# A change to a kernel

A Trainium2 kernel in raw Bass. Each change is traced through the code before it is run; then its result is given, and at the end why.

## The inputs

From the reference program:

~~~python
D_MODEL = 1024
BATCH = 1
SEQ = 256
DEPTH = 2
PLE_DIM = 256
D_FF = 2816
D_RNN = D_MODEL
RNN_BLOCKS = 16
RNN_BW = D_RNN // RNN_BLOCKS
CONV_W = 4
RG_C = 8.0
N_HEADS = 8
HEAD_DIM = 128
D_ATTN = N_HEADS * HEAD_DIM
Q_BLOCK = 128
N_IN = 2 * D_RNN + 3 * D_ATTN + N_HEADS + 2 * D_MODEL
EPS = 1e-6
GRID_W = 64
CTX_LEN = 256
CONV_WIDTH = 31
CONV_PAD = (CONV_WIDTH - 1) // 2
N_Q_HEADS = 16
N_KV_HEADS = 4
HEAD_DIM_2 = 64
WINDOW = 128
BLOCK = 128
ROPE_BASE = 10000.0
NORM_EPS = 1e-6
N_MOD = 9
N_CONV_LAYERS = (DEPTH + 1) // 2
N_ATTN_LAYERS = DEPTH // 2
Q_DIM = N_Q_HEADS * HEAD_DIM_2
KV_DIM = N_KV_HEADS * HEAD_DIM_2
_drawn_inputs = setup_inputs
def setup_inputs(seed=0):
    out = dict(first_inputs(seed))
    for name, value in second_inputs(seed + 1).items():
        if name != "x":
            out[name + "_2"] = value
    return out
def setup_inputs(seed=0):
    import zlib
    import numpy as np
    out = dict(_drawn_inputs(seed))
    spreads = {}
    factors = {'merge_b': 8.0,
     'rg_ba': 24.613,
     'rg_bx': 8.0,
     'q_norm': 5.802,
     'k_norm': 6.455,
     'ple_norm': 4.62,
     'ple_b_gate': 8.0,
     'conv_pw1_b_2': 8.0,
     'conv_dw_b_2': 5.441,
     'conv_ln_g_2': 2.688,
     'conv_ln_b_2': 7.131,
     'conv_pw2_b_2': 4.57,
     'attn_sink_2': 8.0}
    for name, (base, spread) in spreads.items():
        noise = np.random.default_rng([zlib.crc32(name.encode()), seed]).standard_normal(out[name].shape)
        drawn = base * np.exp(spread * noise) if base else spread * noise
        out[name] = __import__('jax').numpy.asarray(drawn.astype(out[name].dtype))
    for name, factor in factors.items():
        out[name] = (out[name] * factor).astype(out[name].dtype)
    return out
~~~

## The kernel

This version passes the check below. Parts that the changes do not touch are left out, as marked.

~~~python
import numpy as np
import concourse.bass as bass
from concourse import mybir
F32 = mybir.dt.float32
F32R = mybir.dt.float32r
ALU = mybir.AluOpType
ACT = mybir.ActivationFunctionType
AX_X = mybir.AxisListType.X
P = 128
T = 256
D = 1024
C = D // P
# ... lines 13 to 21 left out
PAIRS = QH // 2
STEPS = 2 * PAIRS
# ... lines 24 to 165 left out
def build(nc, A, out):
# ... lines 167 to 175 left out
    with ctx:
# ... lines 177 to 227 left out
        MOD = sb("MOD", [P, DEPTH, N_MOD * C, 2])
        cs = sb("cs", [P, C, 32 + 2 * (BATCH - 1)])
        tiny = sb("tiny", [P, 64])
        gain0 = sb("gain0", [P, C])
        S1 = sb("S1", [P, 3, C, 2])
        G1 = sb("G1", [P, 3, C, 2])
        rqk = sb("rqk", [P, T])
        picks = sb("picks", [P, P], F32R)
        both_picks = sb("both_picks", [P, HEADS], F32R)
        eps, fb = half[:, R_LAYER:R_LAYER + 2], cur[0:HEADS, R_LAYER:R_LAYER + 2]
        assert off[0] <= nc.sbuf_usable_end, (off[0], nc.sbuf_usable_end)
        ident, low, up = (co[:, a:a + P] for a in (CO_IDENT, CO_LOW, CO_UP))
        prow = Gb[:].rearrange("p c t -> p (c t)")[:, 0:PAR_TILES * P].rearrange("p (n f) -> p n f", f=P)
        xtok = Qb[:].rearrange("p c t -> p (c t)").rearrange("p (n d) -> p n d", n=2)
        ctok = Kb[:].rearrange("p c t -> p (c t)").rearrange("p (n d) -> p n d", n=2)
        ptok = Vb[:, :, 0:PLE]
        conv_sq = Gb[:].rearrange("p c t -> p (c t)")[:, 0:4 * T].rearrange("p (n f) -> p n f", f=2 * T)
        par_taps = par[:, 3:5, :].rearrange("p n f -> p (n f)")
        scaled = Gb[:].rearrange("p c t -> p (c t)").rearrange("p (n f) -> p n f", f=2 * T)
        otok = Gb[:].rearrange("p c t -> p (c t)").rearrange("p (n d) -> p n d", n=2)
        upad = Vb[:].rearrange("p n d -> p (n d)")[:, 0:4 * (T + 2 * PAD)].rearrange(
            "p (b s t) -> p b s t", b=2, s=2)
        kraw = Gb[:].rearrange("p c t -> p (c t)")[:, 0:1024].rearrange("p (n t) -> p n t", n=2)
        sums_of = [b.rearrange("p c t -> p (c t)").rearrange("p (m s n) -> p m s n", m=BATCH, s=2) for b in (QK[:, 0], QK[:, 1])]
        kdup = Kb[:].rearrange("p c t -> p (c t)").rearrange("p (n t) -> p n t", n=KVH)
        v2 = Vb[:].rearrange("p n d -> p (n d)")[:, 0:4 * 256].rearrange("p (n d) -> p n d", n=4)
        probs2 = ((Pp[:, 0, :], Pp[:, 1, :]), (Ss[:], Rr[:]))
        probsT2 = (Tt[:], Gb[:].rearrange("p c t -> p (c t)")[:, 1024:2048].rearrange("p (n t) -> p n t", n=2))
        sinks = tiny[:, 16:32]
        fz, fe, fa, fsq, facc = (forget[0:HEADS, i, :] for i in range(5))
        dneg = tt_r[:, :, 384:512]
        dhigh, dlow = dneg[0:HEADS], dneg[32:32 + HEADS]
        scores = Tt[:, 0, 0:384]
        probsT = Tt[:, 1, 0:384]
        ps = ctx.enter_context(nc.psum_tensor("ps", [P, 8, 512], F32))
        def sem(name):
            return ctx.enter_context(nc.semaphore(name))
        raw_full = [sem(f"raw_full{i}") for i in range(4)]
        hi_done, lo_done, mm_done = sem("hi_done"), sem("lo_done"), sem("mm_done")
        banks_free = [sem(f"banks_free{i}") for i in range(2)]
        par_in, tok_in, small_in = sem("par_in"), sem("tok_in"), sem("small_in")
        zeroed, ones_there, turned, turned_out = sem("zeroed"), sem("ones_there"), sem("turned"), sem("turned_out")
        eps_there, lam_in, lam_exp, c_tanh, c_there, cs_zeroed = (
            sem(n) for n in ("eps_there", "lam_in", "lam_exp", "c_tanh", "c_there", "cs_zeroed"))
        sqa_done, sqm_done = sem("sqa_done"), sem("sqm_done")
        gain_in, uh_done, u_there, r_there, a_done, ple_tanh = (
            sem(n) for n in ("gain_in", "uh_done", "u_there", "r_there", "a_done", "ple_tanh"))
        rs_done, rb_done = sem("rs_done"), sem("rb_done")
        sq_done, ss_done, std_done, hp_done, hh_done, h_done = (
            sem(n) for n in ("sq_done", "ss_done", "std_done", "hp_done", "hh_done", "h_done"))
        mixp_done, mixh_done = sem("mixp_done"), sem("mixh_done")
        x_normed, final_done = sem("x_normed"), sem("final_done")
        tanh_done, fh_done, f_done = sem("tanh_done"), sem("fh_done"), sem("f_done")
        cur_there, wgate_in, wf_in, rg_mm, rg_tanh, la_done, rg_exp, keep_done, root_done = (
            sem(n) for n in ("cur_there", "wgate_in", "wf_in", "rg_mm", "rg_tanh", "la_done", "rg_exp",
                             "keep_done", "root_done"))
        gelu_sq, gelu_arg, gelu_tanh = sem("gelu_sq"), sem("gelu_arg"), sem("gelu_tanh")
        qk_sq, qk_ss, qk_std = sem("qk_sq"), sem("qk_ss"), sem("qk_std")
        f_mm, f_in, f_abs = sem("f_mm"), sem("f_in"), sem("f_abs")
        y_done, yh_done, ya_done = sem("y_done"), sem("yh_done"), sem("ya_done")
        wfh_done, wfs_there, low_there, rq_there, dneg_there, bc_done, qkn_done, s_done, nmax_done, exp_done, pn_done, tr_done, pt_done, pv_done, oh_done, \
            o_done = (sem(n) for n in ("wfh_done", "wfs_there", "low_there", "rq_there", "dneg_there", "bc_done", "qkn_done", "s_done", "nmax_done", "exp_done",
                                       "pn_done", "tr_done", "pt_done", "pv_done", "oh_done", "o_done"))
        r_done = sem("r_done")
        mp_done, mh_done, m_done = sem("mp_done"), sem("mh_done"), sem("m_done")
        p_in, p_turned, pth_done, p_there = (
            sem(n) for n in ("p_in", "p_turned", "pth_done", "p_there"))
        mod_added = sem("mod_added")
        mod_mm, mod_copied, mod_turned, mod_kept, ro_in = (
            sem(n) for n in ("mod_mm", "mod_copied", "mod_turned", "mod_kept", "ro_in"))
        u_done, taps4_mm, blocks_there, dw_mm = (sem(n) for n in ("u_done", "taps4_mm", "blocks_there", "dw_mm"))
        shifted_in = [sem(f"shifted_in{i}") for i in range(2)]
        shifted_in_act = [sem(f"shifted_in_act{i}") for i in range(2)]
        cv_done, mu_mm, cen_done, csq_done, var_mm, mean_there, var_there, mb_done, cstd_done, z_done, zt_done, zp_done, zh_done, z_there = (
            sem(n) for n in ("cv_done", "mu_mm", "cen_done", "csq_done", "var_mm", "mean_there", "var_there", "mb_done", "cstd_done",
# ... lines 303 to 309 stand in the diff
        out_mm, out_copied, stored = sem("out_mm"), sem("out_copied"), sem("stored")
        def bank(u, t, n=512):
            return ps[:, 2 * u.par + t, 0:n]
        def pair(u):
            return ps[:, 2 * u.par:2 * u.par + 2, 0:T]
        def two(ap):
            return ap.rearrange("p (s n) -> p s n", s=2)
        def rot_bank(i):
            return (4, 5, 4, 6, 7)[i]
        def twice(ap):
            return ap.rearrange("p (s n) -> p s n", s=1).to_broadcast([P, 2, ap.shape[1]])
        def conv_bank(j):
            return 0 if j == C - 1 else 4 + j % 2
        def number(norm):
            return norm + 2 if isinstance(norm, int) and norm > 10 else norm + 1
        def tile_of(w, t, kc_n=C):
            return w[:, 0:kc_n, P * t:P * t + P]
        def sums_at(b):
            return sums_of[list(SPREAD).index(b) % 2]
        def squares_of(i, n, roomy=False, on_pe=False):
            if n == T:
                return Tt[:, i % 2 if on_pe else min(i, 1), :].rearrange("p (s t n) -> p s t n", s=1, t=2)
            if roomy and i in (1, 2):
                return Gb[:, 4 * (i - 1):4 * i, :].rearrange("p (s t) n -> p s t n", s=2)
            return (Pp if i == 0 else Tt)[:].rearrange("p s (t n) -> p s t n", t=2)
        def quarter(ap, g, n):
            return ap[:, g // 2, P * (g % 2):P * (g % 2) + P] if n > T else ap[:, 0, T // 4 * g:T // 4 * (g + 1)]
        def groups_of(k):
            for g in range(3):
                order = FULL_GROUP if g < 2 else LAST_GROUP
                yield g, [(kind, i, Unit(k + len(FULL_GROUP) * g + j)) for j, (kind, i) in enumerate(order)]
        def unscaled(norm):
            return (Hh, Hl) if norm % 4 == 3 else (Fh, Fl)
        def inverse_root(norm):
            return Rr[:, T:2 * T] if norm % 4 == 3 else Ss[:, T:2 * T]
        def gain_of(norm):
            if norm == 0:
                return lambda kc: gain0[:, kc:kc + 1]
            r = (R_FFN1, R_MIX, R_FFN2, R_PLE)[norm % 4]
            return lambda kc: par[:, norm // 4, r + kc:r + kc + 1]
        def head_row(what, h):
            return 32 * (2 * what + h % 2) + h // 2
        mod_rows = Rr[:, T:2 * T]
        block = ctx.enter_context(nc.Block())
        @block.sync
        def _(sp):
            sp.dma_start(co[:], A["co"]).then_inc(tok_in, 16)
            sp.dma_start(xtok, A["x"][0].rearrange("(n p) d -> p n d", p=P)).then_inc(tok_in, 16)
            def row(tile, r, src):
                n = src.shape[0]
                sp.dma_start(prow[r:r + n, tile, :], src).then_inc(par_in, 16)
            def rows_of_layers(tile, r, src):
                n = src.shape[0]
                sp.dma_start(prow[r:r + n, tile:tile + DEPTH, :], src).then_inc(par_in, 16)
            with nc.allow_non_contiguous_dma(reason="a column of gains"):
                sp.dma_start(gain0[:], A["ffn1_norm"][0].rearrange("(c p) -> p c", p=P)).then_inc(gain_in, 16)
            def load_params():
                for r, name in ((R_FFN1, "ffn1_norm"), (R_MIX, "mix_norm"), (R_MERGE, "merge_b"), (R_CONVB, "conv_b"),
                                (R_BA, "rg_ba"), (R_BX, "rg_bx"), (R_LAM, "rg_lambda"), (R_FFN2, "ffn2_norm"),
                                (R_PLE, "ple_norm"), (R_PLEB, "ple_b_gate"), (R_QN, "q_norm"), (R_KN, "k_norm")):
                    rows_of_layers(0, r, A[name].rearrange("l (c p) -> c l p", p=P))
                rows_of_layers(0, R_CONV, A["conv_w"].rearrange("l k (c p) -> (k c) l p", p=P))
                for r, src in ((R_FINAL, A["final_norm"]), (R_PW1B, A["conv_pw1_b_2"][0]), (R_DWB, A["conv_dw_b_2"][0]),
                               (R_LNG, A["conv_ln_g_2"][0]), (R_LNB, A["conv_ln_b_2"][0]), (R_PW2B, A["conv_pw2_b_2"][0]),
                               (R_FING, A["final_g_2"]), (R_C, A["c_2"][0]), (R_CCTX, A["c_ctx_2"])):
                    row(2, r, src.rearrange("(c p) -> c p", p=P))
                row(2, R_NORM, A["norm_g_2"].rearrange("l n (c p) -> (l n c) p", p=P))
                row(3, 0, A["conv_dw_w_2"][0, 0:16].rearrange("k (c p) -> (k c) p", p=P))
                row(4, 0, A["conv_dw_w_2"][0, 16:TAPS].rearrange("k (c p) -> (k c) p", p=P))
                rows_of_layers(5, 0, A["ada_b_2"].rearrange("l (c p) -> c l p", p=P))
                with nc.allow_non_contiguous_dma(reason="sixteen values"):
                    sp.dma_start(fb, A["f_b"].rearrange("l h -> h l")).then_inc(small_in, 16)
                sp.dma_start(tiny[0:1, 48:64], A["attn_sink_2"]).then_inc(small_in, 16)
            def wait_for_slot(u):
                if u.raw < 4:
# ... lines 385 to 431 left out
                sp.wait_ge(rg_mm, l * C + 1)
                for g, name in enumerate(("rg_wa", "rg_wx")):
                    blocks = A[name][l].rearrange("(j e) c d -> e c j d", e=2)
                    for e in range(2):
                        sl = slice(RNN_BW * e, RNN_BW * (e + 1))
                        sp.dma_start(wgate[sl, g, :, sl], blocks[e]).then_inc(wgate_in, 16)
                sp.wait_ge(f_mm, l + 1)
                with nc.allow_non_contiguous_dma(reason="eight columns"):
                    sp.dma_start(wf[:], A["w_in"][l].rearrange("(c p) n -> p c n", p=P)[:, :, 5 * D:5 * D + HEADS]) \
                        .then_inc(wf_in, 16)
                w_in = A["w_in"][l]
                k = l * K_LAYER + K_MIX
                for m in range(M_QK):
                    if m in M_GA:
                        col = 5 * D + HEADS + 256 * M_GA.index(m)
                    elif m in M_RX:
                        col = 256 * M_RX.index(m)
                    else:
                        col = D + 256 * M_RG.index(m)
                    load_cols(Unit(k + m), w_in, col)
                for i in range(8):
                    load_cols(Unit(k + M_QK + i), w_in, 2 * D + (i % 2) * D + 256 * (i // 2))
                for j in range(4):
                    load_cols(Unit(k + M_V + j), w_in, 4 * D + 256 * j)
                for j in range(4):
                    load_cols(Unit(k + M_GB + j), w_in, 6 * D + HEADS + 256 * j)
                for j in range(4):
                    load_cols(Unit(k + M_RNN + j), A["w_rnn_out"][l], 256 * j)
                for j in range(4):
                    load_cols(Unit(k + M_ATT + j), A["w_attn_out"][l], 256 * j)
                for j in range(4):
                    load_cols(Unit(k + M_WO + j), A["w_o"][l], 256 * j)
                sp.wait_ge(pv_done, l * HEADS + HEADS)
                sp.dma_start(ptok, A["p"][l, 0].rearrange("(n p) d -> p n d", p=P)).then_inc(p_in, 16)
                load_ffn(l * K_LAYER + K_FFN2, A["ffn2_w_in"][l], A["ffn2_w_out"][l])
                k = l * K_LAYER + K_PLE
                for j in range(4):
                    load_cols(Unit(k + 2 * j), A["ple_w_gate"][l], 256 * j)
                    load_cols(Unit(k + 2 * j + 1), A["ple_w_proj"][l], 256 * j, PLE // P)
            sp.wait_ge(rg_mm, DEPTH * C + 1)
            sp.dma_start(ro[:], A["ro"]).then_inc(ro_in, 16)
            sp.wait_ge(s_done, DEPTH * HEADS)
            sp.dma_start(ctok, A["ctx_2"][0].rearrange("(n p) d -> p n d", p=P)).then_inc(tok_in, 16)
            load_ffn(K_SECOND, A["ffn1_wi_2"][0], A["ffn1_wo_2"][0])
            pw1 = A["conv_pw1_w_2"][0].rearrange("(c p) (h n) -> p c h n", p=P, h=2)
            pw2 = A["conv_pw2_w_2"][0]
            def spread_taps(j):
                sp.wait_ge(u_done, j + 1)
                if j >= 2:
                    sp.wait_ge(dw_mm, j - 1)
                for g in range(2):
                    for r in range(QUAD):
                        sp.dma_start(shifted[32 * r:32 * r + 32, j % 2, g, :, :],
                                     upad[32 * g:32 * g + 32, j % 2, :, r:r + SHIFTED]).then_inc(shifted_in[j % 2], 16)
            for j in range(C):
                if j >= 6:
                    spread_taps(j - 6)
                load_pair(Unit(K2_CONV + j), pw1[:, :, :, P * j:P * j + P])
            spread_taps(2)
            load_cols(Unit(K2_PW2), pw2, 0, before_member=lambda m: spread_taps(3 + m))
            spread_taps(7)
            for j in range(1, 4):
                load_cols(Unit(K2_PW2 + j), pw2, 256 * j)
            load_ffn(K2_FFN2, A["ffn2_wi_2"][0], A["ffn2_wo_2"][0])
            load_ffn(K2_L1, A["ffn1_wi_2"][1], A["ffn1_wo_2"][1])
            for i, j in enumerate((4, 5, 0, 1, 2, 3)):
                load_cols(Unit(K2_KV + i), A["attn_w_qkv_2"][0], 256 * j)
            for j in range(4):
                load_cols(Unit(K2_WO + j), A["attn_w_o_2"][0], 256 * j)
            load_ffn(K2_FFN4, A["ffn2_wi_2"][1], A["ffn2_wo_2"][1])
            for n in range(2):
                sp.wait_ge(out_copied, 2 * (n + 1))
                sp.dma_start(out[0, n * P:(n + 1) * P, :], otok[:, n, :]).then_inc(stored, 16)
            sp.wait_ge(stored, 32)
        @block.gpsimd
# ... lines 507 to 512 stand in the diff
            pe.sem_inc(rg_mm, 1)
            pe.sem_inc(f_mm, 1)
            def keep_busy(b, n):
                for _ in range(n):
                    nc.tensor.matmul(ps[:, b, 0:P], ident, ident, start=True, stop=True)
            def out_of(u, t, n):
                return bank(u, t, n) if n == T else two(bank(u, t))
            def linear(u, xh, xl, n, kc_n=C, ready=None, tiles=(0, 1), together=True, between={}):
                def products(kc, t):
                    w = slice(P * t, P * t + P)
                    o = out_of(u, t, n)
                    nc.tensor.matmul(o, wh[:, u.par, kc, w], xh(kc), start=(kc == 0), stop=False)
                    nc.tensor.matmul(o, wh[:, u.par, kc, w], xl(kc), start=False, stop=False)
                    return nc.tensor.matmul(o, wl[:, u.par, kc, w], xh(kc), start=False, stop=(kc == kc_n - 1))
                if ready is not None and len(tiles) == 2 and together:
                    pe.wait_ge(lo_done, u.lo_done(1))
                    pe.wait_ge(banks_free[u.par], u.banks_free())
                    for kc in range(kc_n):
                        if kc in between:
                            between[kc]()
                        ready(kc)
                        for t in tiles:
                            mm = products(kc, t)
                            if kc == kc_n - 1:
                                mm.then_inc(mm_done, 1)
                    return
                for t in tiles:
                    pe.wait_ge(lo_done, u.lo_done(t))
                    if t == 0:
                        pe.wait_ge(banks_free[u.par], u.banks_free())
                    for kc in range(kc_n):
                        if t * C + kc in between:
                            between[t * C + kc]()
                        if ready is not None and t == 0:
                            ready(kc)
                        mm = products(kc, t)
                    mm.then_inc(mm_done, 1)
            def part(buf, n, s=0):
                if n == T:
                    return lambda kc: buf[:, s, kc, :]
                return lambda kc: buf[:, 0:2, kc, :]
            def h_ready(norm):
                return lambda kc: pe.wait_ge(h_done, norm * C + (kc + 1))
            def sum_rows(b, ap, n, start, stop):
                for g in range(4):
                    mm = nc.tensor.matmul(ps[32 * g:32 * g + 32, b, 0:n // 4], ones[:, 0:32], quarter(ap, g, n),
                                          start=start, stop=stop)
                return mm
            def sums(norm, last, n):
                if last:
                    pe.wait_ge(sq_done, norm * 4 + 4)
                else:
                    pe.wait_ge(sqa_done, 2 * (norm - 4 * DEPTH - 1) + 2)
                for t in range(2):
                    mm = sum_rows(4, squares_of(3 if last else 0, n)[:, :, t], n, not last and t == 0, last and t == 1)
                if last:
                    mm.then_inc(ss_done, 1)
            def sum_squares(norm, i):
                pe.wait_ge(sq_done, norm * 4 + (i + 1))
                for t in range(2):
                    mm = sum_rows(4, squares_of(i, T, on_pe=True)[:, :, t], T, i == 0 and t == 0, i == 3 and t == 1)
                mm.then_inc(ss_done if i == 3 else sqm_done, 1)
            def spread_roots(b, count, n):
                pe.wait_ge(rs_done, count)
                for g in range(4):
                    one_row = ident[:, 32 * g:32 * g + 1].to_broadcast([P, P])
                    mm = nc.tensor.matmul(ps[:, b, n // 4 * g:n // 4 * (g + 1)], one_row, Rr[:, 0:n // 4], start=True,
                                          stop=True)
                mm.then_inc(rb_done, 1)
            def modulation(b, ms):
                for m in ms:
                    u = ModUnit(b, m)
                    if m == 0:
                        if b == 0:
                            pe.wait_ge(c_there, 1)
# ... lines 588 to 697 left out
            def turn_params():
# ... lines 699 to 704 left out
                nc.tensor.matmul(ps[:, 7, 0:QH], ones[0:1, :], tiny[0:1, 48:64], start=True, stop=True) \
# ... lines 706 to 925 left out
                if j >= 1:
                    depthwise(j - 1)
                if j >= 4:
                    moments(j - 4)
            pe.wait_ge(cv_done, C - 2)
            modulation(BATCH_AT[K2_PW2], (0, 1, 2))
            moments(C - 4)
            moments(C - 3)
            depthwise(C - 1)
            moments(C - 2)
            moments(C - 1)
            modulation(BATCH_AT[K2_PW2], (3,))
            pe.wait_ge(var_there, 1)
            for g in range(4):
                one_row = ident[:, 32 * g:32 * g + 1].to_broadcast([P, P])
                mm = nc.tensor.matmul(ps[:, 6, P * g:P * g + P], one_row, Rr[:, P:2 * P], start=True, stop=True)
            mm.then_inc(mb_done, 1)
            spread_roots(7, 12, 512)
            turn_modulation(BATCH_AT[K2_PW2])
            def z_ready(kc):
                pe.wait_ge(z_there, kc + 1)
            keep_busy(1, 31)
            for j in range(4):
                linear(Unit(K2_PW2 + j), part(Fh, 512), part(Fl, 512), 512, ready=z_ready if j == 0 else None)
            norm_sums(11, 512, K2_FFN2)
            ffn(K2_FFN2, 5, 4, 512, 12, K2_L1)
            ffn(K2_L1, 6, 5, 512, 13, K2_KV)
            pe.wait_ge(ro_in, 16)
            def rotate(i, src):
                ue = Unit(K2_KV if i == 0 else K2_Q + i - 1)
                pe.wait_ge(banks_free[ue.par], ue.read_out())
                if i >= 2:
                    pe.wait_ge(rot_done, i - 1)
                nc.tensor.matmul(two(ps[:, rot_bank(i), :]), ro[:, RO_ROT:RO_ROT + P], src, start=True, stop=True) \
                    .then_inc(rot_mm, 1)
            def q_tiles(i):
                return Qb[:, 2 * i:2 * i + 2, :]
            u = Unit(K2_KV)
            linear(u, part(Hh, 512), part(Hl, 512), 512, ready=h_ready(6))
            u = u.later(1)
            keep_busy(6, 8)
            pe.wait_ge(lo_done, u.lo_done(1))
            pe.wait_ge(banks_free[u.par], u.banks_free())
            for t in range(4):
                tok = slice((t % 2) * P, (t % 2) * P + P)
                o = ps[:, 2 * u.par + t // 2, (t % 2) * T:(t % 2 + 1) * T]
                for kc in range(C):
                    nc.tensor.matmul(o, Hh[:, t // 2, kc, tok], wh[:, u.par, kc, :], start=(kc == 0), stop=False)
                    nc.tensor.matmul(o, Hl[:, t // 2, kc, tok], wh[:, u.par, kc, :], start=False, stop=False)
                    mm = nc.tensor.matmul(o, Hh[:, t // 2, kc, tok], wl[:, u.par, kc, :], start=False,
                                          stop=(kc == C - 1))
            mm.then_inc(mm_done, 2)
            rotate(0, kraw[:, :, 0:T])
            for j in range(4):
                def rotate_last(j=j):
                    rotate(j, q_tiles(j - 1))
                linear(Unit(K2_Q + j), part(Hh, T), part(Hl, T), T, between={C: rotate_last} if j >= 1 else {})
                if j >= 1:
                    continue
                pe.wait_ge(rot_done, 1)
                for kv in range(KVH):
                    if kv >= 2:
                        pe.wait_ge(dup_done, kv - 1)
                    nc.tensor.matmul(ps[:, 6 + kv % 2, :], ro[:, RO_DUP + P * (kv % 2):RO_DUP + P * (kv % 2 + 1)],
                                     kraw[:, kv // 2, :], start=True, stop=True).then_inc(dup_mm, 1)
            pe.wait_ge(dup_done, KVH)
            def scores2(v):
                p, b = divmod(v, 2)
                if v % 4 == 0:
                    pe.wait_ge(rot_done, p // 2 + 2)
                if v >= 2:
                    pe.wait_ge(e2_done, v - 1)
                for e in range(2):
                    rows = slice(HD * e, HD * e + HD)
                    mm = nc.tensor.matmul(ps[:, 2 * (v % 2) + e, :], Qb[rows, p, b * P:(b + 1) * P], kdup[rows, p // 2, :],
# ... lines 1001 to 1007 stand in the diff
                    for kb in range(4):
                        mm = nc.tensor.transpose(ps[:, 4 + e, kb * P:(kb + 1) * P], probs2[v % 2][e][:, kb * P:(kb + 1) * P],
                                                 ident)
                mm.then_inc(tr2_done, 1)
            def head_values2(v):
                p, b = divmod(v, 2)
                pe.wait_ge(pt2_done, v + 1)
                if b == 0 and p >= 2:
                    pe.wait_ge(o2_done, p - 1)
                if v == 2:
                    pe.wait_ge(rot_done, 5)
                for kb in range(4):
                    for e in range(2):
                        mm = nc.tensor.matmul(ps[HD * e:HD * e + HD, 6 + p % 2, b * P:(b + 1) * P],
                                              v2[:, kb, HD * (p // 2):HD * (p // 2) + HD],
                                              probsT2[v % 2][:, e, kb * P:(kb + 1) * P], start=(kb == 0), stop=(kb == 3))
                mm.then_inc(pv2_done, 1)
            for back in (1, 2):
                ue = Unit(K2_WO - back)
                pe.wait_ge(banks_free[ue.par], ue.read_out())
            for i in range(-1, STEPS):
                if i + 1 < STEPS:
                    scores2(i + 1)
                if i == -1:
                    rotate(4, q_tiles(3))
                if i >= 2:
                    head_values2(i - 2)
                if i >= 1:
                    turn_probs2(i - 1)
            def o2_ready(kc):
                pe.wait_ge(o2_done, kc + 1)
            def values_before_last():
                pe.wait_ge(e2_done, STEPS)
                head_values2(STEPS - 2)
            def last_turn():
                turn_probs2(STEPS - 1)
            def last_values():
                head_values2(STEPS - 1)
            for j in range(4):
                linear(Unit(K2_WO + j), part(Fh, T), part(Fl, T), T, ready=o2_ready if j == 0 else None,
                       between={0: values_before_last, 3: last_turn, 6: last_values} if j == 0 else {})
            norm_sums(14, T, K2_FFN4)
            ffn(K2_FFN4, 7, 7, T, 15)
            for n in range(2):
                for b in range(2):
                    for i in range(4):
                        kc = 4 * b + i
                        pe.wait_ge(final_done, kc + 1)
                        mm = nc.tensor.transpose(ps[:, 2 * n + b, i * P:(i + 1) * P],
                                                 Xx[:, kc, n * P:(n + 1) * P], ident)
                    mm.then_inc(out_mm, 1)
        @block.scalar
        def _(act):
            def hi(u, t, late=False):
                if u.last() or (u.held() and not late):
                    return
                if t == 0:
                    act.wait_ge(raw_full[u.slot], u.raw_full())
                act.wait_ge(mm_done, u.split_free(t))
                n = u.depth()
                nc.scalar.activation(tile_of(wh[:, u.par], t, n), tile_of(raw[:, u.slot], t, n), ACT.Copy) \
                    .then_inc(hi_done, 1)
            def copy_modulation(b):
                act.wait_ge(mod_mm, BATCH * (b + 1))
                if b >= 1:
                    act.wait_ge(mod_turned, b)
                nc.scalar.activation(mod_rows, ps[:, 5, 0:T], ACT.Copy).then_inc(mod_copied, 1)
            def tanh_table():
                nc.scalar.activation(eps[:, 1:2], eps[:, 0:1], ACT.Tanh)
            def root_table():
                nc.scalar.activation(eps[:, 1:2], eps[:, 0:1], ACT.Sqrt)
            def stream(u):
                hi(u.later(2), 0)
                hi(u.later(2), 1)
            def squares(norm_i, i, n, u=None, roomy=False):
# ... lines 1083 to 1141 left out
            def ffn(k, fi, n, after, norm=None):
                for g, units in groups_of(k):
                    for j, (kind, i, u) in enumerate(units):
# ... lines 1145 to 1155 left out
                        if u.k in LAM_AT and LAM_AT[u.k][1] == 0:
                            act.wait_ge(lam_in, LAM_AT[u.k][0] + 1)
                            nc.scalar.activation(tiny[:, 32:40], tiny[:, 40:48], ACT.Exp, scale=-1.0).then_inc(lam_exp, 1)
# ... lines 1159 to 1175 left out
            def late_start():
                act.wait_ge(cur_there, 1)
                nc.scalar.activation(tiny[:, 32:48], par[:, 2, R_C:R_C + 16], ACT.Tanh, scale=0.5).then_inc(c_tanh, 1)
# ... lines 1179 to 1190 left out
            for l in range(DEPTH):
# ... lines 1192 to 1281 left out
                def head_exp(h):
                    act.wait_ge(nmax_done, l * HEADS + (h + 1))
                    for b, sl in enumerate((slice(0, P), slice(P, 3 * P))):
                        ins = nc.scalar.activation(scores[:, sl], ps[:, 5, sl], ACT.Exp, bias=tiny[:, b:b + 1],
                                                   accum_out=tiny[:, 2 + b:3 + b])
                    ins.then_inc(exp_done, 1)
                def normalise(h):
                    act.wait_ge(r_done, l * HEADS + (h + 1))
                    for b, sl in enumerate((slice(0, P), slice(P, 3 * P))):
                        ins = nc.scalar.activation(scores[:, sl], scores[:, sl], ACT.Copy, scale=tiny[:, 4 + b:5 + b])
# ... lines 1292 to 1359 left out
            for j in range(C):
# ... lines 1361 to 1364 left out
                nc.scalar.activation(Tt[:, u.par, :], bank(u, 1), ACT.Tanh, scale=0.5, bias=tiny[:, 40 + j:41 + j]) \
# ... lines 1366 to 1386 left out
            for kc in range(C):
# ... lines 1388 to 1390 left out
                nc.scalar.activation(two(Tt[:, kc % 2, :]), QK[:, :, kc, :], ACT.Tanh, scale=tiny[:, kc:kc + 1],
                                     bias=tiny[:, 8 + kc:9 + kc])
# ... lines 1393 to 1429 left out
            def exp2(v):
                act.wait_ge(nm2_done, v + 1)
                c = 8 * (v % 2)
                nc.scalar.activation(tiny[:, c + 4:c + 6], tiny[:, c + 4:c + 6], ACT.Exp)
                for e in range(2):
                    ins = nc.scalar.activation(probs2[v % 2][e], ps[:, 2 * (v % 2) + e, :], ACT.Exp,
                                               bias=tiny[:, c + e:c + e + 1], accum_out=tiny[:, c + 2 + e:c + 3 + e])
# ... lines 1437 to 1442 left out
            for i in range(STEPS + 2):
                if i >= 2:
                    copy_probs2(i - 2)
                if i < STEPS:
# ... lines 1447 to 1460 left out
        def _(dve):
# ... lines 1462 to 1477 left out
            def rms(norm_i, n):
                dve.wait_ge(std_done, norm_i + 1)
                V.reciprocal(Rr[:, 0:n // 4], Rr[:, 0:n // 4]).then_inc(rs_done, 1)
# ... lines 1481 to 1498 left out
            def deferred_norm(norm_i):
                dve.wait_ge(std_done, norm_i + 1)
                V.reciprocal(Rr[:, 0:T // 4], Rr[:, 0:T // 4]).then_inc(rs_done, 1)
# ... lines 1502 to 1649 left out
            def log1p_ratio(o, e, acc):
                V.tensor_scalar(acc, e, 2.0, None, ALU.add)
                dve.drain()
                V.reciprocal(acc, acc)
# ... lines 1654 to 1687 left out
            def layer_constants(l):
                V.tensor_copy(cur[:, 0:R_LAYER], par[:, l, 0:R_LAYER])
                V.tensor_copy(tiny[0:HEADS, 12:13], fb[:, l:l + 1])
# ... lines 1691 to 1700 left out
            def start_modulation():
                dve.wait_ge(c_tanh, 1)
                stt(tiny[:, 48:64], tiny[:, 32:48], 1.0, par[:, 2, R_C:R_C + 16], ALU.add, ALU.mult)
                dve.wait_ge(cs_zeroed, 1)
                dve.drain()
                V.tensor_scalar(cs[:, :, 2 * (BATCH - 1):2 * BATCH], tiny[:, 48:64].rearrange("p (s c) -> p c s", s=2),
                                0.5, None, ALU.mult).then_inc(c_there, 1)
                dve.drain()
            def lam_step(l, j):
                lam = cur[:, R_LAM:R_LAM + C]
                z2, e, acc, neg, o = (tiny[:, a:a + C] for a in (0, 32, 40, 48, 56))
# ... lines 1712 to 1727 left out
            for l in range(DEPTH):
# ... lines 1729 to 1760 left out
                def gelu(u, j):
                    lo(u.later(2), 0)
                    if j == 1:
                        dve.wait_ge(f_mm, l + 2)
                        V.tensor_scalar(fz, ps[0:HEADS, 4, 0:T], tiny[0:HEADS, 12:13], None, ALU.add).then_inc(f_in, 1)
# ... lines 1766 to 1852 left out
                V.reciprocal(rqk[:], rqk[:])
# ... lines 1854 to 1868 left out
                for st in range(HEADS + 1):
# ... lines 1870 to 1892 left out
                    if st < HEADS:
                        dve.wait_ge(s_done, l * HEADS + (st + 1))
                        V.tensor_reduce(tiny[:, 6:7], ps[:, 5, 0:P], AX_X, ALU.max)
                        V.tensor_reduce(tiny[:, 7:8], ps[:, 5, P:3 * P], AX_X, ALU.max)
                        dve.drain()
                        V.tensor_scalar(tiny[:, 0:2], tiny[:, 6:8], -1.0, None, ALU.mult).then_inc(nmax_done, 1)
                    lo(u.later(2), 1)
                    if st < HEADS:
                        dve.wait_ge(exp_done, l * HEADS + (st + 1))
                        V.reciprocal(tiny[:, 4:6], tiny[:, 2:4]).then_inc(r_done, 1)
# ... lines 1903 to 1971 left out
            V.tensor_scalar(tiny[:, 40:48], par[:, 2, R_PW1B + C:R_PW1B + 2 * C], 0.5, None, ALU.mult)
            V.tensor_scalar(tiny[:, 0:16], par[:, 2, R_LNG:R_LNG + 16], 0.5, None, ALU.mult)
# ... lines 1974 to 2000 left out
            for s in range(2):
                V.tensor_tensor(tiny[:, 48 + s * C:48 + (s + 1) * C], MOD[:, 0, 5 * C:6 * C, s], par[:, 2, R_PW2B:R_PW2B + C],
                                ALU.mult)
            for j in range(C):
# ... lines 2005 to 2031 left out
                for s in range(2):
                    x = (Xx, Xc)[s][:, j, :]
                    V.tensor_scalar(x, x, tiny[:, 48 + s * C + j:48 + s * C + j + 1], None, ALU.add)
# ... lines 2035 to 2052 left out
            V.reciprocal(Rr[:, 0:P], Rr[:, 0:P]).then_inc(rs_done, 1)
# ... lines 2054 to 2072 left out
                if kc + 3 < C:
                    about_mean(kc + 3)
                if kc >= 1:
                    z_low(kc - 1)
                dve.drain()
            z_low(C - 1)
            keep_modulation(BATCH_AT[K2_PW2])
            for t in range(2):
                lo(Unit(K2_PW2 + 1), t, True)
            dve.drain()
            for j in range(4):
                u = Unit(K2_PW2 + j)
                lo(u.later(2), 0)
                if j >= 2:
                    add_squares(11, j - 1, 512)
                dve.wait_ge(mm_done, u.mm_done(1))
                add_gated(u, j, 512, gate(1))
                lo(u.later(2), 1)
            norm(11, 512, 4, gain(2), shift(0, 2), K2_FFN2)
            ffn(K2_FFN2, 5, 512, 12, gate(2))
            norm(12, 512, 5, gain(0), shift(1, 0), K2_L1)
            ffn(K2_L1, 6, 512, 13, gate(0))
            norm(13, 512, 6, gain(1), shift(1, 1), K2_KV)
            cos, sin = ro[:, RO_COS:RO_COS + T], ro[:, RO_SIN:RO_SIN + T]
            def both(ap):
                return ap.rearrange("p (s n) -> p s n", s=1).to_broadcast([P, 2, T])
            def rotated(i, tiles):
                dve.wait_ge(rot_mm, i + 1)
                dve.drain()
                V.tensor_tensor(two(Ss[:]), two(ps[:, rot_bank(i), :]), both(sin), ALU.mult)
                V.tensor_tensor(two(Rr[:]), tiles, both(cos), ALU.mult)
                dve.drain()
                V.tensor_tensor(tiles, two(Rr[:]), two(Ss[:]), ALU.add).then_inc(rot_done, 1)
            u = Unit(K2_KV)
            lo(u.later(2), 0)
            dve.wait_ge(mm_done, u.mm_done(1))
            V.tensor_copy(kraw, ps[:, 2 * u.par:2 * u.par + 2, :]).then_inc(banks_free[u.par], 1)
            lo(u.later(2), 1)
            u = u.later(1)
            lo(u.later(2), 0)
            dve.wait_ge(mm_done, u.mm_done(1))
            V.tensor_copy(v2, ps[:, 2 * u.par:2 * u.par + 2, :].rearrange("p b (t d) -> p (b t) d", t=2)) \
                .then_inc(banks_free[u.par], 1)
            lo(u.later(2), 1)
            rotated(0, kraw[:, :, 0:T])
            for j in range(4):
                u = Unit(K2_Q + j)
                lo(u.later(2), 0)
                if j >= 1:
                    rotated(j, Qb[:, 2 * (j - 1):2 * j, :])
                else:
                    dve.wait_ge(mm_done, Unit(K2_Q).mm_done(0))
                    V.memset(edges[:], 0.0)
                    dve.drain()
                    V.tensor_copy(edges[:, 0:P], up)
                    V.tensor_copy(edges[:, 4 * P:5 * P], low)
                lo(u.later(2), 1)
            def low2_out(p):
                dve.wait_ge(oh2_done, p + 1)
                V.tensor_tensor(Fl[:, 0, p, :], ps[:, 6 + p % 2, 0:T], Fh[:, 0, p, :].bitcast(F32),
                                ALU.subtract).then_inc(o2_done, 1)
            def largest2(v):
                p, b = divmod(v, 2)
                c = 8 * (v % 2)
                s = ps[:, 2 * (v % 2):2 * (v % 2) + 2, :]
                dve.wait_ge(s2_done, v + 1)
                mask = edges[:, 0:4 * P] if b else edges[:, 3 * P:7 * P]
                for e in range(2):
                    V.tensor_tensor_reduce(s[:, e, :], s[:, e, :], mask, 1.0, sinks[:, 2 * p + e:2 * p + e + 1], ALU.add, ALU.max,
                                           tiny[:, 32 + e:33 + e])
                dve.drain()
                V.tensor_scalar(tiny[:, c:c + 2], tiny[:, 32:34], -1.0, None, ALU.mult)
                stt(tiny[:, c + 4:c + 6], tiny[:, 32:34], -1.0, sinks[:, 2 * p:2 * p + 2], ALU.mult, ALU.add).then_inc(nm2_done, 1)
            def normalise2(v):
                c = 8 * (v % 2)
# ... lines 2148 to 2159 stand in the diff
                if v + 1 < STEPS:
                    largest2(v + 1)
                normalise2(v)
                if v % 2 == 1 and v >= 5:
                    low2_out((v - 5) // 2)
            low2_out(PAIRS - 2)
            low2_out(PAIRS - 1)
            for j in range(4):
                u = Unit(K2_WO + j)
                lo(u.later(2), 0)
                if j >= 2:
                    add_squares(14, j - 1, T)
                dve.wait_ge(mm_done, u.mm_done(1))
                add_gated(u, j, T, gate(1))
                lo(u.later(2), 1)
            norm(14, T, 7, gain(2), shift(1, 2), K2_FFN4)
            ffn(K2_FFN4, 7, T, 15, gate(2))
            rms(15, T)
            for kc in range(C):
                stt(Xx[:, kc, :], Xx[:, kc, :], par[:, 2, R_FING + kc:R_FING + kc + 1], ps[:, 4, 0:T], ALU.mult, ALU.mult) \
                    .then_inc(final_done, 1)
_INS = ["x", "p", "ffn1_norm", "ffn1_w_in", "ffn1_w_out", "mix_norm", "w_in", "merge_b", "conv_w", "conv_b", "rg_wa",
        "rg_ba", "rg_wx", "rg_bx", "rg_lambda", "f_b", "q_norm", "k_norm", "w_rnn_out", "w_attn_out", "w_o",
        "ffn2_norm", "ffn2_w_in", "ffn2_w_out", "ple_norm", "ple_w_gate", "ple_b_gate", "ple_w_proj", "final_norm",
        "c_2", "ctx_2", "c_ctx_2", "norm_g_2", "ada_w_2", "ada_b_2", "ffn1_wi_2", "ffn1_wo_2", "ffn2_wi_2",
        "ffn2_wo_2", "conv_pw1_w_2", "conv_pw1_b_2", "conv_dw_w_2", "conv_dw_b_2", "conv_ln_g_2", "conv_ln_b_2",
        "conv_pw2_w_2", "conv_pw2_b_2", "attn_w_qkv_2", "attn_w_o_2", "attn_sink_2", "final_g_2"]
def kernel(**inputs):
    import concourse.bacc as bacc
    from concourse.bass_utils import run_bass_kernel_spmd
    nc = bacc.Bacc("TRN2", target_bir_lowering=False, num_devices=1)
    arrays = {f"in_{n}": np.ascontiguousarray(inputs[n]) for n in _INS}
    arrays["in_co"], arrays["in_ro"] = shape_constants()
    aps = {n[3:]: nc.dram_tensor(n, a.shape, F32, kind="ExternalInput").ap() for n, a in arrays.items()}
    out = nc.dram_tensor("out", (1, T, D), F32, kind="ExternalOutput").ap()
    build(nc, aps, out)
    r = run_bass_kernel_spmd(nc, [arrays], core_ids=[0])
    return r.results[0]["out"]
~~~

## The check

Each version is built for the chip and then run in the instruction-level simulator with its race detector on. The run must end, and the outputs must be finite and agree with the reference within bounds. A version can fail by a data race, a semaphore race, a deadlock, NaN or inf, wrong values, a read of memory that it has not written, or a refusal by the build. The simulator fills memory that was never written with NaN and refuses most reads of bytes that still belong to an earlier tile.

## Change 1, to the kernel above

~~~diff
--- before.py
+++ after.py
@@ -303,7 +303,7 @@
                              "z_done", "zt_done", "zp_done", "zh_done", "z_there"))
         rot_mm, rot_done, dup_mm, dup_done, sink_mm, sink_done = (
             sem(n) for n in ("rot_mm", "rot_done", "dup_mm", "dup_done", "sink_mm", "sink_done"))
-        r2_done = sem("r2_done")
+        r2_done, recip2_done = sem("r2_done"), sem("recip2_done")
         s2_done, nm2_done, e2_done, pn2_done, tr2_done, pt2_done, pv2_done, oh2_done, o2_done = (
             sem(n) for n in ("s2_done", "nm2_done", "e2_done", "pn2_done", "tr2_done", "pt2_done", "pv2_done",
                              "oh2_done", "o2_done"))
@@ -507,6 +507,10 @@
         def _(pool):
             nc.gpsimd.memset(cs[:], 0.0).then_inc(cs_zeroed, 1)
             nc.gpsimd.memset(wgate[:], 0.0).then_inc(zeroed, 1)
+            for v in range(STEPS):
+                p = probs2[v % 2][1]
+                pool.wait_ge(recip2_done, v + 1)
+                nc.gpsimd.tensor_scalar(p, p, tiny[:, 8 * (v % 2) + 7:8 * (v % 2) + 8], None, ALU.mult).then_inc(pn2_done, 1)
         @block.tensor
         def _(pe):
             pe.sem_inc(mm_done, 8)
@@ -1001,7 +1005,7 @@
                                           start=True, stop=True)
                 mm.then_inc(s2_done, 1)
             def turn_probs2(v):
-                pe.wait_ge(pn2_done, v + 1)
+                pe.wait_ge(pn2_done, 2 * (v + 1))
                 if v >= 1:
                     pe.wait_ge(pt2_done, v)
                 for e in range(2):
@@ -2148,12 +2152,10 @@
                 dve.wait_ge(e2_done, v + 1)
                 V.tensor_tensor(tiny[:, 34:36], tiny[:, c + 2:c + 4], tiny[:, c + 4:c + 6], ALU.add)
                 dve.drain()
-                V.reciprocal(tiny[:, c + 6:c + 8], tiny[:, 34:36])
-                dve.drain()
-                for e in range(2):
-                    p = probs2[v % 2][e]
-                    ins = V.tensor_scalar(p, p, tiny[:, c + 6 + e:c + 7 + e], None, ALU.mult)
-                ins.then_inc(pn2_done, 1)
+                V.reciprocal(tiny[:, c + 6:c + 8], tiny[:, 34:36]).then_inc(recip2_done, 1)
+                dve.drain()
+                p = probs2[v % 2][0]
+                V.tensor_scalar(p, p, tiny[:, c + 6:c + 7], None, ALU.mult).then_inc(pn2_done, 1)
             largest2(0)
             rotated(4, Qb[:, 6:8, :])
             for v in range(STEPS):
~~~

### Trace

1. The diff in order.
 - Hunk 1 adds the semaphore `recip2_done`.
 - Hunk 2 gives GpSimd a loop over `STEPS`. It waits on `recip2_done`, scales `probs2[v % 2][1]` in place by `tiny[:, 8*(v%2)+7]`, and increments `pn2_done`.
 - Hunk 3 changes the wait in `turn_probs2` from `v + 1` to `2 * (v + 1)`.
 - Hunk 4: `normalise2` on VectorE increments `recip2_done` on the reciprocal, scales only `probs2[v % 2][0]`, and increments `pn2_done`.

2. Sizes and counts. `N_Q_HEADS` is 16. `PAIRS = QH // 2` gives 8 and `STEPS` 16, if `QH` (in the lines left out) is that count; `sinks = tiny[:, 16:32]` agrees. VectorE gives 16 increments of `pn2_done` and GpSimd 16, so 32 in total. The last wait is `2 * 16 = 32`. The totals match, and no wait exceeds the supply.

3. Is the GpSimd operation legal? `probs2 = ((Pp[:, 0, :], Pp[:, 1, :]), (Ss[:], Rr[:]))`, so its operands are `Pp[:, 1, :]` at even `v` and `Rr[:]` at odd `v`. These and `tiny` come from SBUF: `tiny = sb("tiny", [P, 64])`. PSUM is not touched, and the scalar is a `[P, 1]` column. In-place elementwise work keeps each core on its own partitions, so consecutive GpSimd instructions do not read across cores. The operation closes as legal.

4. Who writes the scalar before GpSimd reads it? `V.reciprocal(tiny[:, c + 6:c + 8], tiny[:, 34:36]).then_inc(recip2_done, 1)` writes column 7 at even `v` and column 15 at odd `v`. The increment is attached to the producing instruction. GpSimd at `v = 0` waits for 1, at `v = 7` for 8, at `v = 15` for 16. There is one incrementing engine, in order, so this wait has a single meaning. The probabilities are written by ScalarE's `exp2`; VectorE waits `e2_done >= v + 1` before the reciprocal, so GpSimd inherits that order. This edge is sound.

5. Can GpSimd's new waits block earlier work? The two memsets stand before the loop, and the printed GpSimd block has nothing after it. VectorE's reciprocal does not depend on GpSimd's step of the same `v`. No cycle appears: TensorE waits on both engines, GpSimd on VectorE, and VectorE on ScalarE and on earlier TensorE work.

6. Does `pn2_done >= 2 * (v + 1)` mean that both halves of step `v` are scaled? The sum has two contributors. The wait at `v = 0` is for 2. It is meant to be one from VectorE(0) and one from GpSimd(0). It is also met by VectorE(0) plus VectorE(1) with GpSimd(0) still absent. The question is whether something holds VectorE(1) back until GpSimd(0) has ended.

7. VectorE's path to its second increment. The loop runs `largest2(v + 1)` and then `normalise2(v)`. The order is `largest2(0)`, `rotated(4, ...)`, `largest2(1)`, `normalise2(0)`, `largest2(2)`, `normalise2(1)`. Between the two increments, `largest2(2)` waits `s2_done >= 3`, and `normalise2(1)` waits `e2_done >= 2`.

8. Who gives `s2_done` 3? It is `scores2(2)` on TensorE. The loop `for i in range(-1, STEPS)` issues `scores2(i + 1)`, then `head_values2(i - 2)`, then `turn_probs2(i - 1)`. At `i = 1` the order is `scores2(2)` and then `turn_probs2(0)`. The scores precede the turn on the queue, so `s2_done` reaches 3 without `pn2_done`. `scores2(2)` itself waits `e2_done >= 1`, which ScalarE gives.

9. Who gives `e2_done` 2? It is `exp2(1)`, which waits `nm2_done >= 2`, given by `largest2(1)`, ahead of `normalise2(0)`. It writes `Ss` and `Rr`, not the `Pp` half that GpSimd(0) owns. In ScalarE's loop `copy_probs2` starts at `i = 2`, after `exp2(1)` at `i = 1` in the printed order. Some lines of that loop are left out; the printed ones add no dependence on GpSimd.

10. So VectorE can reach its second `pn2_done` increment with GpSimd(0) unfinished. The value is then 2, `turn_probs2(0)` passes, and TensorE transposes `Pp[:, 1, :]` while GpSimd may be writing it. Before the change the waits counted one engine's in-order increments, so value `v + 1` had one meaning.

11. A middle trip, `v = 6`, waits for 14. The intended mix is 7 and 7. `scores2(8)` at `i = 7` precedes `turn_probs2(6)`, so `largest2(8)` and `normalise2(7)` can run: VectorE 8 plus GpSimd 6 gives 14. The lead is bounded at one step, because `scores2(9)` at `i = 8` follows `turn_probs2(6)` on TensorE. One step of lead is enough.

12. The last trip, `v = 15`, waits for 32. VectorE has only 16 to give, so GpSimd must have given all 16. That wait is exact. It also means GpSimd's last write of `Rr` precedes the later use of `Rr` in `norm(14, ...)`, which follows the attention output. The ambiguity covers `v = 0` to 14.

13. Other reuse: GpSimd(0) reads column 7, and VectorE overwrites it in `normalise2(2)`. That step follows `largest2(3)`, which needs `scores2(3)` at `i = 2`, after `turn_probs2(0)`. This order rests on the same ambiguous wait, so it falls with step 10. It is not a separate defect.

14. Weighing. The certain structural fault is that one semaphore collects unordered increments from VectorE and GpSimd, while waits below the total can be met by different mixes. The unordered TensorE read of the second half is its consequence. The usual timing may well let GpSimd finish first, since `largest2(2)` and `exp2(1)` take time, so wrong values are less likely to show. The Trainium skill's architecture page says that engines run in parallel and synchronize only through semaphores, so nothing else orders GpSimd(0) before VectorE(1). The forecast is a semaphore race on `pn2_done`, with a data race on `probs2` as the second candidate.

Verdict before the run: it fails with a semaphore race (chance of passing: 6 in 100).

### Result

The version failed with a semaphore race.

~~~text
SemaphoreRace: DVE (I-33635) increments semaphore 229:pn2_done from 2 to 3 and is not ordered after PE (I-21342)'s wait for it >= 2, which can be met by Pool (I-1624) (incremented it to 2) and also by this update: on hardware the wait may pass after either.
~~~

## Trying a fix

Steps 6 to 10 found this fault: PE's wait for `pn2_done` >= 2 is `turn_probs2(0)`. The Pool (I-1624) update belongs to step 0; the DVE update from 2 to 3 is `normalise2(1)`. A repair must count each engine's halves on a semaphore of its own.

~~~diff
--- before.py
+++ after.py
@@ -304,5 +304,5 @@
         rot_mm, rot_done, dup_mm, dup_done, sink_mm, sink_done = (
             sem(n) for n in ("rot_mm", "rot_done", "dup_mm", "dup_done", "sink_mm", "sink_done"))
-        r2_done, recip2_done = sem("r2_done"), sem("recip2_done")
+        r2_done, recip2_done, pool_pn2_done = sem("r2_done"), sem("recip2_done"), sem("pool_pn2_done")
         s2_done, nm2_done, e2_done, pn2_done, tr2_done, pt2_done, pv2_done, oh2_done, o2_done = (
             sem(n) for n in ("s2_done", "nm2_done", "e2_done", "pn2_done", "tr2_done", "pt2_done", "pv2_done",
@@ -511,5 +511,5 @@
                 p = probs2[v % 2][1]
                 pool.wait_ge(recip2_done, v + 1)
-                nc.gpsimd.tensor_scalar(p, p, tiny[:, 8 * (v % 2) + 7:8 * (v % 2) + 8], None, ALU.mult).then_inc(pn2_done, 1)
+                nc.gpsimd.tensor_scalar(p, p, tiny[:, 8 * (v % 2) + 7:8 * (v % 2) + 8], None, ALU.mult).then_inc(pool_pn2_done, 1)
         @block.tensor
         def _(pe):
@@ -1006,5 +1006,6 @@
                 mm.then_inc(s2_done, 1)
             def turn_probs2(v):
-                pe.wait_ge(pn2_done, 2 * (v + 1))
+                pe.wait_ge(pn2_done, v + 1)
+                pe.wait_ge(pool_pn2_done, v + 1)
                 if v >= 1:
                     pe.wait_ge(pt2_done, v)
~~~

Each semaphore now has one in-order incrementing engine and ends at 16, so `turn_probs2(v)` needs both halves of its own step. Through `tr2_done` that likely also orders the reuse of the probabilities and of columns 7 and 15 after GpSimd. The new risks are one more semaphore, with `pn2_done` numbered 229 of 256, and a wait on `pn2_done` in left-out lines. Both look small. Chance of passing: 88 in 100.

The patched version passed the check.

The run confirms that the two counts order both halves and that no second fault shows; the patched version was not run on a chip. The patch cures the fault and keeps GpSimd's share of the scaling. It gives up one semaphore and no overlap, since both waits ask only for step `v`. The try's `tr2_done` remark rests on left-out lines for the reuse of the probabilities, and the try says only "likely"; the reuse of columns 7 and 15 is ordered by printed lines, through `s2_done`, except the last, in `normalise2(15)`, which rests on `tr2_done` and left-out lines too. The try's "must" was also too strict: a semaphore for each engine is one repair, and ordering VectorE's next increment after GpSimd's current one would be another. The printed lines show no other place to mend.

## Why change 1 failed

A wait on a count made of increments of 1 says who has finished only if an increment that it did not count comes after the wait, or after the increments that it counted. The message reports that VectorE's increment in `normalise2(1)` is not ordered after the wait for 2; the code shows that it is not ordered after GpSimd's increment of step 0 either. Before the change, VectorE's queue order supplied it.

The result on a chip could be wrong: the code lets TensorE transpose `Pp[:, 1, :]` before GpSimd has scaled it. No run printed here showed wrong values.

The trace in hindsight. The forecast was right. Steps 6 to 10 decided it. Recounted, 16 and 16 increments make 32, 8 plus 6 meets the wait for 14 at `v = 6`, and the wait for 32 at `v = 15` needs all 16 from GpSimd. The one-step lead in step 11 also holds. The result settles step 6's question. Step 2 leaned on the unprinted `QH`, step 3 on the unprinted allocations of `Pp` and `Rr`, and step 9 on the partly omitted ScalarE loop. Step 13's column reuse is no second fault: in the patched version the wait on `pool_pn2_done` before `scores2(3)` orders it.

To carry over. When work behind one semaphore is split between two engines and the wait value doubled, check whether one engine can post its next increment before the other posts its current one; if it can, the sum no longer says who has finished.
